# A change to a kernel

A Trainium2 kernel in Tile. Each change is traced through the code before it is run; then its result is given, and at the end why.

## The inputs

From the reference program:

~~~python
D_MODEL = 1024
BATCH = 1
SEQ = 512
DEPTH = 2
N_MIXERS = 2
N_HGRN_LAYERS = (DEPTH + 1) // 2
N_ATTN_LAYERS = DEPTH // 2
HGRN_EXPAND = 128
HGRN_HEADS = D_MODEL // HGRN_EXPAND
HGRN_KEY_DIM = HGRN_EXPAND
HGRN_VAL_DIM = D_MODEL // HGRN_HEADS
HGRN_QK_WIDTH = HGRN_HEADS * HGRN_KEY_DIM
HGRN_V_WIDTH = HGRN_HEADS * HGRN_VAL_DIM
HGRN_IN_WIDTH = 2 * HGRN_QK_WIDTH + 2 * HGRN_V_WIDTH
HGRN_CHUNK = 64
ATTN_HEAD_DIM = 128
DILATED_GROUPS = ((128, 1), (512, 4), (2048, 16))
HEADS_PER_GROUP = 4
N_GROUPS = len(DILATED_GROUPS)
ATTN_HEADS = HEADS_PER_GROUP * N_GROUPS
ATTN_WIDTH = ATTN_HEADS * ATTN_HEAD_DIM
ROPE_THETA = 10000.0
D_FF = ((8 * D_MODEL // 3 + 255) // 256) * 256
NORM_EPS = 1e-6
DEPTH_2 = 1
D_RNN = D_MODEL
RG_HEADS = 4
RG_BLOCK = D_RNN // RG_HEADS
RG_C = 8.0
CONV4_WIDTH = 4
D_CONV = D_MODEL
CONV3_WIDTH = 3
D_FF_2 = ((8 * D_MODEL + 3 * 256 - 1) // (3 * 256)) * 256
PLE_DIM = 256
EPS = 1e-6
W_IN = sum(IN_SPLITS)
_drawn_inputs = setup_inputs
def setup_inputs(seed=0):
    out = dict(first_inputs(seed))
    for name, value in second_inputs(seed + 1).items():
        if name != "x":
            out[name + "_2"] = value
    return out
def setup_inputs(seed=0):
    import zlib
    import numpy as np
    out = dict(_drawn_inputs(seed))
    spreads = {}
    factors = {'hgrn_out_norm': 3.08,
     'b_rg_r_2': 61.482,
     'b_rg_i_2': 32.893,
     'g_ple_2': 7.301,
     'norm_ffn': 3.586,
     'attn_w_qkv': 3.229,
     'attn_w_out': 3.226}
    for name, (base, spread) in spreads.items():
        noise = np.random.default_rng([zlib.crc32(name.encode()), seed]).standard_normal(out[name].shape)
        drawn = base * np.exp(spread * noise) if base else spread * noise
        out[name] = __import__('jax').numpy.asarray(drawn.astype(out[name].dtype))
    for name, factor in factors.items():
        out[name] = (out[name] * factor).astype(out[name].dtype)
    return out
~~~

## The kernel

This version passes the check below.

~~~python
from contextlib import ExitStack
import concourse.bass as bass
import concourse.tile as tile
from concourse import mybir
from concourse._compat import with_exitstack
F32 = mybir.dt.float32
F32R = mybir.dt.float32r
U8 = mybir.dt.uint8
AF = mybir.ActivationFunctionType
ALU = mybir.AluOpType
AX = mybir.AxisListType
P = 128
T = 512
NB = T // P
D = 1024
KD = D // P
DFF = 2816
KF = DFF // P
EPS = 1e-6
NEG = -1e30
HEADS = 8
DILS = (1, 4, 16)
ASCALE = 128 ** -0.5
_VEC = {}
_nv = 0
for _name, _n in (
    ("norm_mix", 16), ("norm_ffn", 16), ("lb", 24), ("final_norm", 8), ("g_mix", 8),
    ("conv4_w", 32), ("conv4_b", 8), ("b_r", 8), ("b_i", 8), ("lam", 8), ("conv3_w", 24),
    ("g_ffn", 8), ("g_ple", 8), ("g_final", 8), ("out_norm", 1),
):
    _VEC[_name] = (_nv, _n)
    _nv += _n
NVEC = _nv
def weave(*gens):
    live = [[g, 0, n] for g, n in gens]
    while live:
        e = min(live, key=lambda e: (e[1] + 0.5) / e[2])
        if next(e[0], live) is live:
            live.remove(e)
        e[1] += 1
def run(gen, steps=None):
    if steps is None:
        for _ in gen:
            pass
    else:
        for _ in range(steps):
            next(gen, None)
def chain(*gens):
    for g in gens:
        yield from g
@with_exitstack
def model(ctx: ExitStack, tc: tile.TileContext, a: dict, out: bass.AP):
    nc = tc.nc
    const = ctx.enter_context(tc.tile_pool(name="const", bufs=1))
    wp = ctx.enter_context(tc.tile_pool(name="wp", bufs=1))
    act = ctx.enter_context(tc.tile_pool(name="act", bufs=1))
    sm = ctx.enter_context(tc.tile_pool(name="sm", bufs=1))
    psp = ctx.enter_context(tc.tile_pool(name="psp", bufs=8, space=bass.MemoryType.PSUM))
    V, S, G, PE = nc.vector, nc.scalar, nc.gpsimd, nc.tensor
    def t2k(dt=F32, name="t"):
        return act.tile([P, T], dt, tag="t", name=name, bufs=57)
    def small(n, tag, bufs=2):
        return sm.tile([P, n], F32, tag=tag, name=tag, bufs=bufs)
    def psum(name="ps"):
        return psp.tile([P, T], F32, tag="ps", name=name)
    def f(x):
        return x.bitcast(F32)
    vec = const.tile([P, NVEC], F32, name="vec")
    nc.sync.dma_start(vec, a["vec"])
    h = [t2k(name="h") for _ in range(KD)]
    raw0 = [wp.tile([P, KD * P], F32, tag="raw", name="raw", bufs=3) for _ in range(2)]
    for k in range(KD):
        if k % 4 == 0:
            for i in range(2):
                c = slice(k * P, (k + 4) * P)
                nc.sync.dma_start(raw0[i][:, c], a["hgrn_fq"][0, :, i * KD * P + k * P:i * KD * P + (k + 4) * P])
                if i == 0 and k == 0:
                    nc.sync.dma_start(h[0], a["xT"][0])
        if k:
            nc.sync.dma_start(h[k], a["xT"][k])
    pin = tc.keep_in_program_order
    def par(name, i=0, n=1):
        o = _VEC[name][0] + i
        return vec[:, o:o + n]
    ident = const.tile([P, P], F32, name="ident")
    nc.sync.dma_start(ident, a["ident"])
    masks = const.tile([P, 7, 64], F32, name="masks")
    nc.sync.dma_start(masks, a["hmask"])
    ones = const.tile([P, P], F32, name="ones")
    G.memset(ones, 1.0)
    nhalf = const.tile([P, NB], F32, name="nhalf")
    G.memset(nhalf, -0.5)
    def weights(src, n, shape):
        size = shape[0] * shape[1]
        raw = wp.tile([P, n * size], F32, tag="raw", name="raw", bufs=3)
        if len(src.shape) == 3:
            nc.sync.dma_start(raw.rearrange("p (n x) -> p n x", n=n), src.rearrange("n p x -> p n x"))
        else:
            nc.sync.dma_start(raw, src)
        got = []
        for i in range(n):
            x = raw[:, i * size:(i + 1) * size]
            hi = wp.tile([P, size], F32R, tag="hi", name="whi", bufs=4)
            S.copy(hi, x)
            lo = wp.tile([P, size], F32R, tag="lo", name="wlo", bufs=4)
            V.tensor_sub(lo, x, f(hi))
            got.append([t.rearrange("p (k m) -> p k m", k=shape[0]) for t in (hi, lo)])
        return got
    def mm3(ps, wh, wl, xh, xl, start, stop):
        PE.matmul(ps, wh, xh, start=start, stop=False)
        PE.matmul(ps, wh, xl, start=False, stop=False)
        PE.matmul(ps, wl, xh, start=False, stop=stop)
    def group(items, xs, *cuts):
        n = len(xs)
        at = (0, *cuts, n)
        for lo, hi in zip(at[:-1], at[1:]):
            for ps, w in items:
                for k in range(lo, hi):
                    per = n // (len(w) // 2)
                    wh, wl = w[2 * (k // per):2 * (k // per) + 2]
                    mm3(ps, wh[:, k % per], wl[:, k % per], xs[k][0], xs[k][1], k == 0, k == n - 1)
                    yield
    def split(src, name="u"):
        hi = t2k(F32R, name + "h")
        S.copy(hi, src)
        lo = t2k(F32R, name + "l")
        V.tensor_sub(lo, src, f(hi))
        return hi, lo
    def split_scaled(src, scale, name="u", pin=lambda x: x):
        hi = t2k(F32R, name + "h")
        pin(S.activation(hi, src, AF.Copy, scale=scale))
        lo = t2k(F32R, name + "l")
        pin(V.scalar_tensor_tensor(lo, src, scale, f(hi), op0=ALU.mult, op1=ALU.subtract))
        return hi, lo
    def rstd_of(ss, n, tag, width):
        ms = small(width, tag + "m")
        V.tensor_scalar(ms, ss, 1.0 / n, EPS, op0=ALU.mult, op1=ALU.add)
        r = small(width, tag + "r")
        G.tensor_tensor(r, ms, nhalf[:, :width], op=ALU.pow)
        return r
    class Norm:
        def __init__(self, gains=None):
            self.gains, self.u, self.acc, self.pre, self.acc2 = gains, [], None, None, None
        def feed(self, k, x):
            self.part(k, x)
            self.square(x, k)
        def part(self, k, x):
            if self.gains is not None:
                self.u.append(split_scaled(x, self.gains[:, k:k + 1]))
        def add_square(self, acc, x, scale=1.0):
            sq = t2k(name="sq")
            S.activation(sq, x, AF.Square, scale=scale)
            if acc is None:
                return sq
            n = t2k(name="acc")
            V.tensor_add(n, acc, sq)
            return n
        def square(self, x, k):
            self.acc = self.add_square(self.acc, x)
            if self.pre is not None:
                self.acc2 = self.add_square(self.acc2, x, self.pre[:, k:k + 1])
        def total(self, acc):
            ps = psum("psn")
            for b in range(NB):
                PE.matmul(ps[:, b:b + 1], acc[:, b * P:(b + 1) * P], ones[:, 0:1], start=True, stop=True)
            return ps[:, 0:NB]
        def diag(self, r):
            dg = t2k(name="dg")
            for b in range(NB):
                V.tensor_scalar(dg[:, b * P:(b + 1) * P], ident, r[:, b:b + 1], None, op0=ALU.mult)
            return dg
        def mean(self):
            self.r = rstd_of(self.total(self.acc), D, "rms", NB)
            if self.pre is not None:
                v = small(NB, "rms_v")
                V.tensor_mul(v, self.total(self.acc2), self.r)
                v2 = small(NB, "rms_v2")
                V.tensor_mul(v2, v, self.r)
                r2 = rstd_of(v2, D, "rms2", NB)
                rr = small(NB, "rms_rr")
                V.tensor_mul(rr, self.r, r2)
                self.dg1, self.r = self.r, rr
            self.dg = self.diag(self.r)
        def spread(self, keep=True):
            ps = psum("psR")
            PE.matmul(ps, ones, self.dg, start=True, stop=True)
            if keep:
                self.R = t2k(name="R")
                S.copy(self.R, ps)
            else:
                self.R = ps
    def with_norm(gen, norm, wait=20, more=7):
        run(gen, wait)
        norm.mean()
        run(gen, more)
        norm.spread()
        run(gen)
    def add_to(hs, k, ps, nxt=None):
        n = t2k(name="h")
        V.tensor_add(n, hs[k], ps)
        hs[k] = n
        if nxt:
            nxt.feed(k, n)
    def scaled(ps, by, name):
        t = t2k(name=name)
        V.tensor_mul(t, ps, by)
        return t
    def hgrn(nxt):
        nm = Norm(par("norm_mix", 0, 8))
        w = [[wp.tile([P, KD * P], F32R, tag=t, name="w" + t, bufs=4) for t in ("hi", "lo")] for _ in range(2)]
        def part(i, k):
            c = slice(k * P, (k + 4) * P)
            pin(S.copy(w[i][0][:, c], raw0[i][:, c]))
            pin(V.tensor_sub(w[i][1][:, c], raw0[i][:, c], f(w[i][0][:, c])))
        for k in range(KD):
            if k % 4 == 0:
                part(0, k)
            nm.u.append(split_scaled(h[k], par("norm_mix", k), pin=pin))
            if k % 4 == 0:
                part(1, k)
        u = nm.u
        w = [[t.rearrange("p (k m) -> p k m", k=KD) for t in x] for x in w]
        ps2 = psum("psf"), psum("psq")
        run(group(list(zip(ps2, w)), u, *range(1, KD)))
        for k in range(KD):
            nm.square(h[k], k)
        lg = [par("lb", 8 * i, 8) for i in range(3)]
        mx = small(8, "lbm", 1)
        pin(V.tensor_max(mx, lg[0], lg[1]))
        mx2 = small(8, "lbm2", 1)
        V.tensor_max(mx2, mx, lg[2])
        e = small(24, "lbe", 1)
        for i in range(3):
            V.tensor_sub(e[:, 8 * i:8 * i + 8], lg[i], mx2)
        e2 = small(24, "lbe2", 1)
        S.activation(e2, e, AF.Exp)
        den = small(8, "lbd", 1)
        V.tensor_add(den, e2[:, 0:8], e2[:, 8:16])
        den2 = small(8, "lbd2", 1)
        V.tensor_add(den2, den, e2[:, 16:24])
        rec = small(8, "lbr", 1)
        V.reciprocal(rec, den2)
        lb = small(8, "lb", 1)
        V.tensor_mul(lb, e2[:, 0:8], rec)
        c2 = small(8, "c2", 1)
        V.tensor_scalar(c2, lb, -0.5, 0.5, op0=ALU.mult, op1=ALU.add)
        c1 = small(8, "c1", 1)
        V.tensor_add(c1, lb, c2)
        nc2 = small(8, "nc2", 1)
        V.tensor_scalar(nc2, c2, -1.0, None, op0=ALU.mult)
        mask4 = const.tile([P, 7, 256], U8, name="mask4")
        vals, gates, yTs = {}, {}, {}
        ys = [None] * HEADS
        def values(c):
            pss = [psum(f"psv{b}") for b in range(NB)]
            for kh in range(2):
                w = weights(a["hgrn_i"][c, kh], 2, (2, T))
                for k in range(4 * kh, 4 * kh + 4):
                    hi, lo = w[k // 2 % 2]
                    for b in range(NB):
                        uh, ul = (x[:, b * P:(b + 1) * P] for x in u[k])
                        PE.matmul(pss[b], uh, hi[:, k % 2, :], start=k == 0, stop=False)
                        PE.matmul(pss[b], uh, lo[:, k % 2, :], start=False, stop=False)
                        PE.matmul(pss[b], ul, hi[:, k % 2, :], start=False, stop=k == KD - 1)
                        yield
            for b in range(NB):
                v = t2k(name="v")
                S.activation(v, pss[b], AF.Copy, scale=nm.r[:, b:b + 1])
                vals[c, b] = v
        def right(x, m):
            return x.rearrange("p (n two m) -> p n two m", two=2, m=m)[:, :, 1, :]
        def left(x, m):
            return x.rearrange("p (n two m) -> p n two m", two=2, m=m)[:, :, 0, :]
        def front(hd, psf, psq):
            f1 = scaled(psf, nm.R, "f1")
            th = t2k(name="th")
            S.activation(th, f1, AF.Tanh, scale=0.5)
            fg = t2k(name="fg")
            V.tensor_scalar(fg, th, c2[:, hd:hd + 1], c1[:, hd:hd + 1], op0=ALU.mult, op1=ALU.add)
            kB = t2k(name="kB")
            V.tensor_scalar(kB, th, nc2[:, hd:hd + 1], c2[:, hd:hd + 1], op0=ALU.mult, op1=ALU.add)
            q1 = scaled(psq, nm.R, "q1")
            q = t2k(name="q")
            S.activation(q, q1, AF.Silu)
            return q, kB, fg
        heads = {}
        def head_qf(hd, done=True):
            w = weights(a["hgrn_fq"][hd], 2, (KD, P))
            psf = psum("psf")
            yield from group([(psf, w[0])], u)
            psq = psum("psq")
            yield from group([(psq, w[1])], u)
            heads[hd] = front(hd, psf, psq) if done else (psf, psq)
        def grow(A, kB, tot, m):
            n = T // (2 * m)
            tv = tot.rearrange("p (n two) -> p n two", two=2)
            V.tensor_mul(right(A, m), right(A, m), tv[:, :, 0:1].to_broadcast([P, n, m]))
            V.tensor_mul(left(kB, m), left(kB, m), tv[:, :, 1:2].to_broadcast([P, n, m]))
        def head_scores(hd):
            q, kB, fg = heads.pop(hd)
            ps = psum("psd")
            for b in range(NB):
                c = slice(b * P, (b + 1) * P)
                PE.matmul(ps[:, c], kB[:, c], q[:, c], start=True, stop=True)
            sc = t2k(name="sc")
            V.tensor_mul(sc.rearrange("p (b t) -> p b t", b=NB), ps.rearrange("p (b t) -> p b t", b=NB),
                         ident.unsqueeze(1).to_broadcast([P, NB, P]))
            A = t2k(name="A")
            V.tensor_mul(A, q, fg)
            yield
            tot = fg
            m = 1
            for lv in range(7):
                ps = psum("psl")
                for b in range(NB):
                    c = slice(b * P, (b + 1) * P)
                    PE.matmul(ps[:, b * 64:(b + 1) * 64].rearrange("p (n m) -> p n m", m=m), kB[:, c],
                              right(A[:, c], m), start=True, stop=True)
                grow(A, kB, tot, m)
                nt = sm.tile([P, T // (2 * m)], F32, tag=f"tot{lv}", name=f"tot{lv}", bufs=2)
                V.tensor_mul(nt, tot[:, 0::2], tot[:, 1::2])
                tot = nt
                V.copy_predicated(right(sc, m), mask4[:, lv].rearrange("p (n m) -> p n m", m=m),
                                  ps[:, 0:256].rearrange("p (n m) -> p n m", m=m))
                m *= 2
                yield
            psa = psum("psa")
            for i, (s, t) in enumerate(((0, 1), (2, 3))):
                PE.matmul(psa[:, i * P:(i + 1) * P], kB[:, s * P:(s + 1) * P], A[:, t * P:(t + 1) * P],
                          start=True, stop=True)
            grow(A, kB, tot, m)
            sa = act.tile([P, 2 * P], F32, tag="sa", name="sa", bufs=2)
            S.copy(sa, psa[:, 0:2 * P])
            yield
            psb = psum("psb")
            for s in range(2):
                PE.matmul(psb[:, s * 256:(s + 1) * 256], kB[:, s * P:(s + 1) * P], A[:, 256:512],
                          start=True, stop=True)
            sb = t2k(name="sb")
            S.copy(sb, psb)
            heads[hd] = sc, sa, sb
            yield
        def head_out(hd):
            sc, sa, sb = heads.pop(hd)
            c, o = divmod(hd, 4)
            vv = [vals[c, b][:, o * P:(o + 1) * P] for b in range(NB)]
            ps = psum("pso")
            def parts(t):
                got = [(sc[:, t * P:(t + 1) * P], t)]
                if t in (1, 3):
                    got.append((sa[:, (t // 2) * P:(t // 2 + 1) * P], t - 1))
                if t >= 2:
                    for s in range(2):
                        got.append((sb[:, s * 256 + (t - 2) * P:s * 256 + (t - 1) * P], s))
                return got
            ss = small(NB, "oss")
            sq = t2k(name="osq")
            for t in range(NB):
                got = parts(t)
                for i, (w, s) in enumerate(got):
                    PE.matmul(ps[:, t * P:(t + 1) * P], w, vv[s], start=i == 0, stop=i == len(got) - 1)
                yield
            for t in range(NB):
                S.activation(sq[:, t * P:(t + 1) * P], ps[:, t * P:(t + 1) * P], AF.Square, accum_out=ss[:, t:t + 1])
            rs = rstd_of(ss, P, "on", NB)
            y = t2k(name="y")
            V.tensor_mul(y.rearrange("p (b v) -> p b v", b=NB), ps.rearrange("p (b v) -> p b v", b=NB),
                         rs.unsqueeze(2).to_broadcast([P, NB, P]))
            yield
            yield
            pt = psum("pst")
            for b in range(NB):
                PE.transpose(pt[:, b * P:(b + 1) * P], y[:, b * P:(b + 1) * P], ident)
            yT = t2k(name="yT")
            S.activation(yT, pt, AF.Copy, scale=par("out_norm"))
            yTs[hd] = yT
            merge(hd)
            yield
        def gate(hd):
            w = weights(a["hgrn_g"][hd], 1, (KD, P))
            ps = psum("psg")
            yield from group([(ps, w[0])], u)
            g1 = scaled(ps, nm.R, "g1")
            gs = t2k(name="gs")
            S.activation(gs, g1, AF.Silu)
            gates[hd] = gs
            merge(hd)
        def merge(hd):
            if hd in yTs and hd in gates:
                z = t2k(name="z")
                V.tensor_mul(z, yTs.pop(hd), gates.pop(hd))
                ys[hd] = split(z, "y")
        with_norm(head_qf(1, False), nm, 6, 6)
        heads[0] = front(0, *ps2)
        heads[1] = front(1, *heads[1])
        pin(V.tensor_copy(mask4.rearrange("p l (b x) -> p l b x", b=NB), masks.unsqueeze(2).to_broadcast([P, 7, NB, 64])))
        weave((head_scores(0), 11), (head_scores(1), 11),
              (chain(values(0), head_qf(2), head_qf(3), values(1)), 96))
        weave((head_scores(2), 11), (head_scores(3), 11), (chain(head_out(0), head_out(1)), 14),
              (chain(head_qf(4), head_qf(5), gate(0), gate(1)), 48))
        weave((head_scores(4), 11), (head_scores(5), 11), (chain(head_out(2), head_out(3)), 14),
              (chain(head_qf(6), head_qf(7), gate(2), gate(3)), 48))
        weave((head_scores(6), 11), (head_scores(7), 11), (chain(head_out(4), head_out(5)), 14),
              (chain(*[gate(i) for i in range(4, 8)]), 32))
        last = chain(head_out(6), head_out(7))
        items = []
        for mp in range(2):
            w = weights(a["hgrn_out"][mp], 2, (KD, P))
            items += [(psum("psm"), w[i]) for i in range(2)]
        class Ys:
            def __len__(self):
                return KD
            def __getitem__(self, k):
                return ys[k]
        weave((group(items, Ys(), KD - 2), 32), (last, 19))
        for m in range(4):
            add_to(h, m, items[m][0], nxt)
        for mp in range(2, 4):
            w = weights(a["hgrn_out"][mp], 2, (KD, P))
            for i in range(2):
                ps = psum("psm")
                run(group([(ps, w[i])], ys))
                add_to(h, 2 * mp + i, ps, nxt)
    def ffn(hs, nm, w_in, w_down, nxt, between=None):
        u = nm.u
        hid = []
        def hidden(psg, psu):
            g1 = scaled(psg, nm.R, "g1")
            gs = t2k(name="gs")
            S.activation(gs, g1, AF.Silu)
            u1 = scaled(psu, nm.R, "u1")
            z = t2k(name="hid")
            V.tensor_mul(z, u1, gs)
            hid.append(z)
        items = []
        for j in range(2):
            w = weights(a[w_in][j], 2, (KD, P))
            items += [(psum("psgu"), w[i]) for i in range(2)]
        with_norm(group(items, u, 4), nm)
        for j in range(2):
            hidden(items[2 * j][0], items[2 * j + 1][0])
        first = {}
        for j in range(2, KF):
            w = weights(a[w_in][j], 2, (KD, P))
            psg, psu = psum("psg"), psum("psu")
            run(group([(psg, w[0])], u))
            run(group([(psu, w[1])], u))
            if j == KF - 1:
                for k in range(2):
                    first[k] = split(hid[k], "hd")
            hidden(psg, psu)
        due = []
        for mh in range(2):
            pss = [psum(f"psd{i}") for i in range(4)]
            w = {}
            for k in range(KF):
                if k % 4 == 0:
                    n = min(2, (KF - k) // 2)
                    got = weights(a[w_down][mh, k // 2:k // 2 + n], n, (2, T))
                    for i in range(n):
                        w[k // 2 + i] = got[i]
                hi, lo = w[k // 2]
                xh, xl = first.pop(k, None) or split(hid[k], "hd")
                for m in range(4):
                    c = slice(m * P, (m + 1) * P)
                    mm3(pss[m], hi[:, k % 2, c], lo[:, k % 2, c], xh, xl, k == 0, k == KF - 1)
                if due and k % 3 == 2:
                    add_to(hs, *due.pop(0), nxt)
            due += [(4 * mh + m, pss[m]) for m in range(4)]
            if mh == 0:
                for k in range(2):
                    first[k] = split(hid[k], "hd")
                if between:
                    between()
        for m, ps in due:
            add_to(hs, m, ps)
        for m, _ in due:
            nxt.part(m, hs[m])
        for m, _ in due:
            nxt.square(hs[m], m)
    def attention(nm, nxt):
        ropes = const.tile([P, 2, T], F32, name="ropes")
        pin(nc.sync.dma_start(ropes, a["rope"]))
        amask = const.tile([P, 3, P], F32, name="amask")
        pin(nc.sync.dma_start(amask, a["amask"]))
        maskr = const.tile([P, 3, P], F32R, name="maskr")
        pin(S.copy(maskr, amask))
        identr = const.tile([P, P], F32R, name="identr")
        pin(S.copy(identr, ident))
        u = nm.u
        def order(x, dil):
            return x.rearrange("p (j r) -> p r j", r=dil)
        def roped(ps, dil, name):
            t1 = t2k(name="t1")
            V.tensor_mul(t1, ps, cs[0])
            t2 = t2k(name="t2")
            V.tensor_mul(t2[0:64], ps[64:128], cs[1][64:128])
            V.tensor_mul(t2[64:128], ps[0:64], cs[1][0:64])
            o = t2k(name=name)
            V.tensor_add(o.rearrange("p (r j) -> p r j", r=dil), order(t1, dil), order(t2, dil))
            return o
        cs, qk, pr, st = [], {}, {}, {}
        def pair(j):
            w = weights(a["attn_qk"][j], 2, (KD, P))
            return [(psum("psqk"), w[i]) for i in range(2)]
        def rope_pair(j, items):
            qk[j] = roped(items[0][0], DILS[j // 4], "Q"), roped(items[1][0], DILS[j // 4], "K")
        def pairs(g):
            for j in range(4 * g, 4 * g + 4):
                items = pair(j)
                yield from group(items, u)
                rope_pair(j, items)
        def by_head(x):
            return x.rearrange("p (h s) -> p h s", h=4)
        def scores(g):
            for b in range(NB):
                st[g, b] = sm.tile([P, 2, 4], F32, tag=f"st{g}{b}", name=f"st{g}{b}")
                units = [(b, 0 if g < 2 else 2)] + ([(b - 1, 1)] if g == 0 and b else [])
                pss = []
                for s, mk in units:
                    ps = psum("pss")
                    PE.matmul(by_head(ps), identr, maskr[:, mk].unsqueeze(1).to_broadcast([P, 4, P]),
                              start=True, stop=False)
                    for i in range(4):
                        q, k = qk[4 * g + i]
                        PE.matmul(ps[:, i * P:(i + 1) * P], q[:, b * P:(b + 1) * P], k[:, s * P:(s + 1) * P],
                                  start=False, stop=i == 3)
                    pss.append(ps)
                    yield
                m, l = st[g, b][:, 0, :], st[g, b][:, 1, :]
                V.reduce_max(m, by_head(pss[0]), axis=AX.X)
                if len(units) > 1:
                    m2 = small(4, "mx2")
                    V.reduce_max(m2, by_head(pss[1]), axis=AX.X)
                    V.tensor_max(m, m, m2)
                nb = small(4, "nb")
                V.tensor_scalar(nb, m, -ASCALE, None, op0=ALU.mult)
                ls = [l] + [small(4, "l2") for _ in units[1:]]
                for (s, _), ps, ll in zip(units, pss, ls):
                    p = t2k(name="prob")
                    for i in range(4):
                        S.activation(p[:, i * P:(i + 1) * P], ps[:, i * P:(i + 1) * P], AF.Exp, scale=ASCALE,
                                     bias=nb[:, i:i + 1], accum_out=ll[:, i:i + 1])
                    pr.setdefault((g, b), []).append((s, p))
                if len(units) > 1:
                    V.tensor_add(l, l, ls[1])
        ctok = {}
        def stats():
            nat = {}
            for w in range(2):
                for g, dil in enumerate(DILS):
                    ps = psum("psst")
                    for b in range(NB):
                        PE.transpose(ps[0:4, b * P:(b + 1) * P], st[g, b][:, w, :], ident)
                    nat[w, g] = t2k(name="nat")[0:4]
                    S.copy(nat[w, g].rearrange("p (j r) -> p j r", r=dil), ps[0:4].rearrange("p (r j) -> p j r", r=dil))
                    yield
            top = t2k(name="top")[0:4]
            V.tensor_max(top, nat[0, 0], nat[0, 1])
            V.tensor_max(top, top, nat[0, 2])
            den = t2k(name="den")[0:4]
            for g in range(3):
                V.tensor_sub(nat[0, g], nat[0, g], top)
                S.activation(nat[0, g], nat[0, g], AF.Exp, scale=ASCALE)
                V.tensor_mul(nat[1, g], nat[1, g], nat[0, g])
            V.tensor_add(den, nat[1, 0], nat[1, 1])
            V.tensor_add(den, den, nat[1, 2])
            for _ in range(12):
                yield
            ps = psum("psc")
            for w in range(2):
                for g, dil in enumerate(DILS):
                    x = nat[0, g] if w == 0 else den
                    if dil > NB:
                        y = t2k(name="nato")[0:4]
                        S.copy(y.rearrange("p (r j) -> p r j", r=dil), order(x, dil))
                        x, dil = y, 1
                    x = order(x, dil)
                    for b in range(NB):
                        c = 4 * (12 * w + NB * g + b)
                        xx = x[:, b, :] if dil == NB else x[:, 0, b * P:(b + 1) * P]
                        PE.transpose(ps[:, c:c + 4], xx, ident[0:4, 0:4])
                    yield
            rec = small(48, "rec", 1)
            V.reciprocal(rec, ps[:, 48:96])
            ct = small(48, "ctok", 1)
            V.tensor_mul(ct, ps[:, 0:48], rec)
            ctok[0] = ct
        vt = {}
        def values():
            for hp in range(6):
                w = weights(a["attn_v"][hp], 2, (KD, P))
                for i in range(2):
                    hd = 2 * hp + i
                    dil = DILS[hd // 4]
                    ps = psum("psv")
                    yield from group([(ps, w[i])], u)
                    vf = t2k(name="vf")
                    V.tensor_mul(vf.rearrange("p (r j) -> p r j", r=dil), order(ps, dil), order(nm.R, dil))
                    late.append((hd, vf))
                    if len(late) > 1:
                        turn()
            turn()
        late = []
        def turn():
            hd, vf = late.pop(0)
            pt = psum("psvt")
            for b in range(NB):
                PE.transpose(pt[:, b * P:(b + 1) * P], vf[:, b * P:(b + 1) * P], ident)
            v = t2k(name="vt")
            S.copy(v, pt)
            vt[hd] = v
        os = [None] * 12
        def outs(g):
            dil = DILS[g]
            pts = {}
            for b in range(NB):
                for s, p in pr.pop((g, b)):
                    x = t2k(name="pn")
                    c = ctok[0][:, (g * NB + b) * 4:(g * NB + b) * 4 + 4]
                    V.tensor_mul(by_head(x), by_head(p), c.unsqueeze(2).to_broadcast([P, 4, P]))
                    pt = psum("pspt")
                    for i in range(4):
                        PE.transpose(pt[:, i * P:(i + 1) * P], x[:, i * P:(i + 1) * P], ident)
                    y = t2k(name="pT")
                    S.copy(y, pt)
                    pts.setdefault(b, []).append((s, y))
                    yield
            for i in range(4):
                ps = psum("pso")
                v = vt.pop(4 * g + i)
                for b in range(NB):
                    for n, (s, y) in enumerate(pts[b]):
                        PE.matmul(ps[:, b * P:(b + 1) * P], v[:, s * P:(s + 1) * P],
                                  y[:, i * P:(i + 1) * P], start=n == 0, stop=n == len(pts[b]) - 1)
                src = ps.rearrange("p (r j) -> p j r", r=dil)
                oh = t2k(F32R, "oh")
                S.copy(oh.rearrange("p (j r) -> p j r", r=dil), src)
                ol = t2k(F32R, "ol")
                V.tensor_sub(ol.rearrange("p (j r) -> p j r", r=dil), src, f(oh).rearrange("p (j r) -> p j r", r=dil))
                os[4 * g + i] = oh, ol
                yield
        items = pair(0) + pair(1)
        with_norm(group(items, u, 4), nm)
        for i in range(2):
            cs.append(t2k(name="cs"))
            V.tensor_mul(cs[i], ropes[:, i, :], nm.R)
        for j in range(2):
            rope_pair(j, items[2 * j:2 * j + 2])
        for j in range(2, 4):
            items = pair(j)
            run(group(items, u))
            rope_pair(j, items)
        weave((pairs(1), 64), (scores(0), 7))
        weave((pairs(2), 64), (scores(1), 4))
        vg = values()
        sg = chain(scores(2), stats(), outs(0), outs(1))
        run(vg, 3)
        weave((vg, 93), (sg, 4 + 24 + 11 + 8))
        class Os:
            def __len__(self):
                return 12
            def __getitem__(self, k):
                return os[k]
        items = []
        for m in range(2):
            w = weights(a["attn_out"][m], 2, (6, P))
            items.append((psum("psm"), w[0] + w[1]))
        weave((group(items, Os(), 8), 24), (outs(2), 10))
        for m in range(2):
            add_to(h, m, items[m][0], nxt)
        for m in range(2, KD):
            w = weights(a["attn_out"][m], 2, (6, P))
            ps = psum("psm")
            run(group([(ps, w[0] + w[1])], os))
            add_to(h, m, ps, nxt)
    def hybrid_norm():
        gg = small(8, "gg", 1)
        V.tensor_mul(gg, par("final_norm", 0, 8), par("g_mix", 0, 8))
        n = Norm(gg)
        n.pre = par("final_norm", 0, 8)
        return n
    def hybrid(n1, nxt):
        lam = par("lam", 0, 8)
        ab = small(8, "sp_a", 1)
        pin(V.tensor_scalar(ab, lam, -1.0, None, op0=ALU.mult))
        V.tensor_tensor(ab, ab, lam, op=ALU.min)
        z = small(8, "sp_z", 1)
        pin(S.activation(z, ab, AF.Exp))
        d = small(8, "sp_d", 1)
        V.tensor_scalar(d, z, 2.0, None, op0=ALU.add)
        V.reciprocal(d, d)
        w = small(8, "sp_w", 1)
        V.tensor_mul(w, z, d)
        w2 = small(8, "sp_w2", 1)
        V.tensor_mul(w2, w, w)
        s = small(8, "sp_s", 1)
        G.memset(s, 2.0 / 17)
        for n in (15, 13, 11, 9, 7, 5, 3, 1):
            V.tensor_mul(s, s, w2)
            V.tensor_scalar(s, s, 2.0 / n, None, op0=ALU.add)
        V.tensor_mul(s, s, w)
        neg = small(8, "sp_n", 1)
        V.tensor_scalar(neg, lam, -1.0, 0.0, op0=ALU.mult, op1=ALU.max)
        sp2 = small(8, "sp2", 1)
        V.tensor_add(sp2, s, neg)
        V.tensor_scalar(sp2, sp2, 2.0, None, op0=ALU.mult)
        sp4 = small(8, "sp4", 1)
        V.tensor_scalar(sp4, sp2, -2.0, None, op0=ALU.mult)
        hb = small(16, "hb", 1)
        V.tensor_scalar(hb[:, 0:8], par("b_r", 0, 8), 0.5, None, op0=ALU.mult)
        V.tensor_scalar(hb[:, 8:16], par("b_i", 0, 8), 0.5, None, op0=ALU.mult)
        u = n1.u
        fac = {}
        def stream(name, c):
            w = weights(a["w2_" + name][c], 2, (KD, P))
            return [(psum("ps_" + name), w[i]) for i in range(2)]
        def go(name, c):
            items = stream(name, c)
            run(group(items, u))
            return [ps for ps, _ in items]
        xc, us, hs = {}, {}, {}
        def padded(name):
            xp = act.tile([P, T + 4], F32, tag="xp", name=name, bufs=2)
            G.memset(xp[:, 0:4], 0.0)
            return xp
        def rnn_in(c, pss):
            for i in range(2):
                j = 2 * c + i
                xp = padded("xp")
                V.tensor_mul(xp[:, 4:T + 4], pss[i], fac["R"])
                y = t2k(name="xc")
                V.tensor_scalar(y, xp[:, 4:T + 4], par("conv4_w", 24 + j), par("conv4_b", j),
                                op0=ALU.mult, op1=ALU.add)
                for k in range(3):
                    V.scalar_tensor_tensor(y, xp[:, 1 + k:T + 1 + k], par("conv4_w", 8 * k + j), y,
                                           op0=ALU.mult, op1=ALU.add)
                xc[j] = y
                us[j] = split(y, "xc")
        def gates(c):
            w = weights(a["w2_rg"][c], 2, (2, 2 * P))
            tg = []
            for which in range(2):
                hi, lo = w[which]
                for i in range(2):
                    ps = psum("ps_rg")
                    for k in range(2):
                        cc = slice(i * P, (i + 1) * P)
                        mm3(ps, hi[:, k, cc], lo[:, k, cc], us[2 * c + k][0], us[2 * c + k][1], k == 0, k == 1)
                    t = t2k(name="tg")
                    j = 2 * c + i
                    S.activation(t, ps, AF.Tanh, scale=0.5, bias=hb[:, 8 * which + j:8 * which + j + 1])
                    tg.append(t)
            tps, das = [], []
            for i in range(2):
                j = 2 * c + i
                tp = t2k(name="tp")
                S.activation(tp, tg[i], AF.Tanh, scale=sp2[:, j:j + 1], bias=sp2[:, j:j + 1])
                tps.append(tp)
                da = t2k(name="da")
                S.activation(da, tg[i], AF.Exp, scale=sp4[:, j:j + 1], bias=sp4[:, j:j + 1])
                das.append(da)
            for i in range(2):
                S.activation(tps[i], tps[i], AF.Sqrt, scale=0.25)
            for i in range(2):
                j = 2 * c + i
                gx = t2k(name="gx")
                V.scalar_tensor_tensor(gx, tg[2 + i], 1.0, xc.pop(j), op0=ALU.add, op1=ALU.mult)
                V.scalar_tensor_tensor(tps[i], das[i], 1.0, tps[i], op0=ALU.add, op1=ALU.mult)
                V.tensor_mul(gx, gx, tps[i])
                hs[j] = t2k(name="hs")
                V.tensor_tensor_scan(hs[j], das[i], gx, 0.0, op0=ALU.mult, op1=ALU.add)
                us.pop(j)
        def conv_in(pc, px, c):
            got = []
            for i in range(2):
                j = 2 * c + i
                c1 = scaled(pc[i], fac["RS"], "c1")
                xp = padded("cx")
                V.tensor_mul(xp[:, 4:T + 4], px[i], c1)
                y = t2k(name="cv")
                V.tensor_scalar(y, xp[:, 4:T + 4], par("conv3_w", 16 + j), None, op0=ALU.mult)
                for k in range(2):
                    V.scalar_tensor_tensor(y, xp[:, 2 + k:T + 2 + k], par("conv3_w", 8 * k + j), y,
                                           op0=ALU.mult, op1=ALU.add)
                V.tensor_mul(y, y, fac["R"])
                got.append(y)
            return got
        ms = [None] * 8
        rx0, cc0 = stream("rnn_x", 0), stream("conv_c", 0)
        g = chain(group(rx0 + cc0, u, 4))
        run(g, 20)
        n1.mean()
        run(g, 9)
        n1.spread()
        run(g)
        fac["R"] = n1.R
        fac["RS"] = t2k(name="RS")
        V.tensor_mul(fac["RS"], fac["R"], fac["R"])
        rx1, cx0 = stream("rnn_x", 1), stream("conv_x", 0)
        run(group(rx1 + cx0, u))
        rnn_in(0, [ps for ps, _ in rx0])
        pc = [ps for ps, _ in cc0]
        px = [ps for ps, _ in cx0]
        rnn_in(1, [ps for ps, _ in rx1])
        for c in range(4):
            cv = conv_in(pc, px, c)
            pb = go("conv_b", c)
            for i in range(2):
                V.tensor_mul(cv[i], pb[i], cv[i])
            gates(c)
            pg = go("gate_conv", c)
            for i in range(2):
                g1 = scaled(pg[i], fac["R"], "g1")
                S.activation(g1, g1, AF.Tanh, scale=0.5)
                V.scalar_tensor_tensor(cv[i], g1, 1.0, cv[i], op0=ALU.add, op1=ALU.mult)
            if c < 2:
                rnn_in(c + 2, go("rnn_x", c + 2))
            py = go("rnn_y", c)
            yr = []
            for i in range(2):
                y1 = scaled(py[i], fac["R"], "y1")
                S.activation(y1, y1, AF.Gelu_apprx_tanh)
                V.tensor_mul(y1, y1, hs.pop(2 * c + i))
                yr.append(y1)
            pr = go("gate_rnn", c)
            for i in range(2):
                g1 = scaled(pr[i], fac["R"], "g2")
                S.activation(g1, g1, AF.Tanh, scale=0.5)
                V.scalar_tensor_tensor(yr[i], g1, 1.0, yr[i], op0=ALU.add, op1=ALU.mult)
                m = t2k(name="mg")
                V.tensor_add(m, yr[i], cv[i])
                V.tensor_scalar(m, m, 0.5, None, op0=ALU.mult)
                ms[2 * c + i] = split(m, "mg")
            if c < 3:
                pc = go("conv_c", c + 1)
                px = go("conv_x", c + 1)
        dg = n1.diag(n1.dg1)
        ps = psum("psR1")
        PE.matmul(ps, ones, dg, start=True, stop=True)
        x2 = []
        for k in range(KD):
            n = t2k(name="x2")
            V.scalar_tensor_tensor(n, h[k], par("final_norm", k), ps, op0=ALU.mult, op1=ALU.mult)
            x2.append(n)
        items = []
        for mp in range(2):
            w = weights(a["w2_out"][mp], 2, (KD, P))
            items += [(psum("psm"), w[i]) for i in range(2)]
        run(group(items, ms, 6))
        for m in range(4):
            add_to(x2, m, items[m][0], nxt)
        for mp in range(2, 4):
            w = weights(a["w2_out"][mp], 2, (KD, P))
            for i in range(2):
                ps = psum("psm")
                run(group([(ps, w[i])], ms))
                add_to(x2, 2 * mp + i, ps, nxt)
        return x2
    pt = []
    def ple_in():
        for k in range(2):
            p = t2k(name="p")
            pin(nc.sync.dma_start(p, a["pT"][k]))
            pt.append(split(p, "p"))
    def ple(x, nm, nxt):
        wpl = []
        for half in range(2):
            wh, wl = weights(a["w_ple"][half], 1, (2, T))[0]
            for m in range(4):
                ps = psum("pspl")
                for k in range(2):
                    c = slice(m * P, (m + 1) * P)
                    mm3(ps, wh[:, k, c], wl[:, k, c], pt[k][0], pt[k][1], k == 0, k == 1)
                e = t2k(name="pe")
                S.activation(e, ps, AF.Copy, scale=0.5)
                wpl.append(e)
        def merge(m, ps):
            g1 = scaled(ps, nm.R, "g1")
            S.activation(g1, g1, AF.Tanh, scale=0.5)
            e = t2k(name="ge")
            V.scalar_tensor_tensor(e, g1, 1.0, wpl[m], op0=ALU.add, op1=ALU.mult)
            n = t2k(name="h")
            V.tensor_add(n, x[m], e)
            x[m] = n
            nxt.feed(m, n)
        items = []
        for mp in range(2):
            w = weights(a["w_ple_gate"][mp], 2, (KD, P))
            items += [(psum("psgt"), w[i]) for i in range(2)]
        with_norm(group(items, nm.u, 4), nm, 10, 6)
        for m in range(4):
            merge(m, items[m][0])
        for mp in range(2, 4):
            w = weights(a["w_ple_gate"][mp], 2, (KD, P))
            for i in range(2):
                ps = psum("psgt")
                run(group([(ps, w[i])], nm.u))
                merge(2 * mp + i, ps)
    n_ffn0 = Norm(par("norm_ffn", 0, 8))
    hgrn(n_ffn0)
    n_att = Norm(par("norm_mix", 8, 8))
    ffn(h, n_ffn0, "ffn_in0", "ffn_down0", n_att)
    n_ffn1 = Norm(par("norm_ffn", 8, 8))
    attention(n_att, n_ffn1)
    n_hyb = hybrid_norm()
    ffn(h, n_ffn1, "ffn_in1", "ffn_down1", n_hyb)
    n_ffn2 = Norm(par("g_ffn", 0, 8))
    x = hybrid(n_hyb, n_ffn2)
    n_ple = Norm(par("g_ple", 0, 8))
    ffn(x, n_ffn2, "gate_up2", "down2", n_ple, ple_in)
    n_fin = Norm()
    ple(x, n_ple, n_fin)
    n_fin.mean()
    n_fin.spread(keep=False)
    for k in range(KD):
        o = t2k(name="o")
        V.scalar_tensor_tensor(o, x[k], par("g_final", k), n_fin.R, op0=ALU.mult, op1=ALU.mult)
        (nc.sync if k % 2 else nc.scalar).dma_start(out[k], o)
def _cols(w, mc=P, n=2):
    k, m = w.shape
    return w.reshape(k // P, P, m // (n * mc), n, mc).transpose(2, 1, 3, 0, 4).reshape(m // (n * mc), P, -1)
def _rows(w, mc, kt):
    k, n = w.shape
    return w.reshape(k // (P * kt), kt, P, n // mc, mc).transpose(3, 0, 2, 1, 4).reshape(n // mc, k // (P * kt), P, -1)
def _pairs(w1, w2):
    import numpy as np
    k, n = w1.shape
    w = np.stack([w1.reshape(k, n // P, P), w2.reshape(k, n // P, P)], axis=2).reshape(k, 2 * n)
    return _cols(w)
def _vec(v):
    v = v.reshape(-1, P)
    return v.T
def _constants():
    import numpy as np
    ident = np.eye(P, dtype=np.float32)
    s, t = np.arange(P)[:, None], np.arange(P)[None, :]
    hmask = np.zeros((P, 7, 64), np.float32)
    for lv in range(7):
        m = 1 << lv
        rt = np.array([x for x in range(P) if (x // m) % 2])[None, :]
        hmask[:, lv] = ((s // (2 * m) == rt // (2 * m)) & ((s // m) % 2 == 0)).astype(np.float32)
    q, k = s, t
    am = np.stack([k <= q, k >= q, (k // 32 == q // 32) & (k <= q)], axis=1)
    amask = np.where(am, np.float32(0), np.float32(NEG)).astype(np.float32)
    inv = (1.0 / (np.float32(10000.0) ** (np.arange(0, P, 2, dtype=np.float32) / np.float32(P)))).astype(np.float32)
    ang = inv[:, None] * np.arange(T, dtype=np.float32)[None, :]
    c, sn = np.cos(ang).astype(np.float32), np.sin(ang).astype(np.float32)
    rope = np.stack([np.concatenate([c, c]), np.concatenate([sn, -sn])], axis=1)
    return {"ident": ident, "hmask": hmask, "amask": amask, "rope": rope}
def _arrays(i):
    import numpy as np
    g = {}
    g["xT"] = i["x"][0].T.reshape(KD, P, T)
    g["pT"] = i["p_2"][0, 0].T.reshape(2, P, T)
    w = i["hgrn_w_in"][0]
    q, fg, v, gt = (w[:, n * D:(n + 1) * D] for n in range(4))
    g["hgrn_fq"] = _pairs(fg, q)
    g["hgrn_i"] = _rows(v, T, 4)
    g["hgrn_g"] = _cols(gt, n=1)
    g["hgrn_out"] = _cols(i["hgrn_w_out"][0])
    w = i["attn_w_qkv"][0]
    n = w.shape[1] // 3
    g["attn_qk"] = _pairs(w[:, :n], w[:, n:2 * n])
    g["attn_v"] = _cols(w[:, 2 * n:])
    g["attn_out"] = _cols(i["attn_w_out"][0], n=1)
    for l in range(2):
        g[f"ffn_in{l}"] = _pairs(i["ffn_w_in"][l][:, :DFF], i["ffn_w_in"][l][:, DFF:])
        g[f"ffn_down{l}"] = _rows(i["ffn_w_down"][l], T, 2)
    w = i["w_in_2"][0]
    for n, name in enumerate(("rnn_x", "rnn_y", "conv_b", "conv_c", "conv_x", "gate_rnn", "gate_conv")):
        g["w2_" + name] = _cols(w[:, n * D:(n + 1) * D])
    rg = np.concatenate([i["w_rg_r_2"][0], i["w_rg_i_2"][0]], axis=2)
    g["w2_rg"] = np.stack([_cols(x, 2 * P)[0] for x in rg])
    g["w2_out"] = _cols(i["w_out_2"][0])
    g["gate_up2"] = _pairs(i["w_gate_up_2"][0][:, :DFF], i["w_gate_up_2"][0][:, DFF:])
    g["down2"] = _rows(i["w_down_2"][0], T, 2)
    g["w_ple_gate"] = _cols(i["w_ple_gate_2"][0])
    g["w_ple"] = _rows(i["w_ple_2"][0], T, 2)[:, 0]
    src = {
        "norm_mix": i["norm_mix"], "norm_ffn": i["norm_ffn"], "lb": i["hgrn_lb_logits"],
        "final_norm": i["final_norm"], "g_mix": i["g_mix_2"], "conv4_w": i["conv4_w_2"], "conv4_b": i["conv4_b_2"],
        "b_r": i["b_rg_r_2"], "b_i": i["b_rg_i_2"], "lam": i["lru_lambda_2"], "conv3_w": i["conv3_w_2"],
        "g_ffn": i["g_ffn_2"], "g_ple": i["g_ple_2"], "g_final": i["g_final_2"], "out_norm": i["hgrn_out_norm"],
    }
    g["vec"] = np.concatenate([_vec(src[n]) for n in _VEC], axis=1)
    g.update(_constants())
    return {n: np.ascontiguousarray(x) for n, x in g.items()}
def kernel(**inputs):
    import numpy as np
    import concourse.bacc as bacc
    from concourse.bass_utils import run_bass_kernel_spmd
    nc = bacc.Bacc("TRN2", target_bir_lowering=False, num_devices=1)
    host = _arrays({n: np.asarray(x) for n, x in inputs.items()})
    arrays, args = {}, {}
    for n, x in host.items():
        arrays[f"in_{n}"] = x
        args[n] = nc.dram_tensor(f"in_{n}", x.shape, mybir.dt.from_np(x.dtype), kind="ExternalInput").ap()
    out = nc.dram_tensor("out_0", (KD, P, T), F32, kind="ExternalOutput").ap()
    with tile.TileContext(nc) as tc:
        model(tc, args, out)
    r = run_bass_kernel_spmd(nc, [arrays], core_ids=[0])
    got = r.results[0]["out_0"]
    return np.ascontiguousarray(got.reshape(D, T).T)[None]
~~~

## The check

Each version is built for the chip and then run in the instruction-level simulator with its race detector on. The run must end, and the outputs must be finite and agree with the reference within bounds. A version can fail by a data race, a semaphore race, a deadlock, NaN or inf, wrong values, a read of memory that it has not written, or a refusal by the build. The simulator fills memory that was never written with NaN and refuses most reads of bytes that still belong to an earlier tile. Tile gives a tile its slot at its first write; tiles of one tag take their slots in the order in which the code first writes them, while other ready work may be reordered; a deadlock over slots is found when the kernel is built. The race detector takes semaphore waits and drains, with what follows from them, as order. Queue order serves between TensorE's matmuls and transposes, except in the row-tile case below; on another engine it does not order a compute instruction's write after an earlier compute instruction's read, whatever the distance. It also counts as data races, when nothing orders them, two engines on one PSUM bank and 32-partition quadrant, reads included; two matmuls from different row tiles of one tiling mode into one bank and quadrant; and two Pool instructions in which different Q7 cores both read or both write the same 16 partitions, the cores being counted from each operand's start partition. A wait on an engine's compute instruction covers its earlier compute instructions. Most reads of SBUF or PSUM bytes last written under another tensor's name are refused, padding included.

## Change 1, to the kernel above

~~~diff
--- before.py
+++ after.py
@@ -45,6 +45,9 @@
     else:
         for _ in range(steps):
             next(gen, None)
+def until(gen, steps):
+    for _ in range(steps):
+        yield next(gen)
 def chain(*gens):
     for g in gens:
         yield from g
@@ -390,12 +393,13 @@
                 z = t2k(name="z")
                 V.tensor_mul(z, yTs.pop(hd), gates.pop(hd))
                 ys[hd] = split(z, "y")
-        with_norm(head_qf(1, False), nm, 6, 6)
+        qf2 = head_qf(2)
+        with_norm(chain(head_qf(1, False), until(qf2, 14)), nm, 16, 6)
         heads[0] = front(0, *ps2)
         heads[1] = front(1, *heads[1])
         pin(V.tensor_copy(mask4.rearrange("p l (b x) -> p l b x", b=NB), masks.unsqueeze(2).to_broadcast([P, 7, NB, 64])))
         weave((head_scores(0), 11), (head_scores(1), 11),
-              (chain(values(0), head_qf(2), head_qf(3), values(1)), 96))
+              (chain(qf2, values(0), head_qf(3), values(1)), 82))
         weave((head_scores(2), 11), (head_scores(3), 11), (chain(head_out(0), head_out(1)), 14),
               (chain(head_qf(4), head_qf(5), gate(0), gate(1)), 48))
         weave((head_scores(4), 11), (head_scores(5), 11), (chain(head_out(2), head_out(3)), 14),
@@ -787,6 +791,7 @@
                 got.append(y)
             return got
         ms = [None] * 8
+        x2 = []
         rx0, cc0 = stream("rnn_x", 0), stream("conv_c", 0)
         g = chain(group(rx0 + cc0, u, 4))
         run(g, 20)
@@ -832,17 +837,17 @@
                 V.tensor_add(m, yr[i], cv[i])
                 V.tensor_scalar(m, m, 0.5, None, op0=ALU.mult)
                 ms[2 * c + i] = split(m, "mg")
+            if c == 1:
+                dg = n1.diag(n1.dg1)
+                ps = psum("psR1")
+                PE.matmul(ps, ones, dg, start=True, stop=True)
+                for k in range(KD):
+                    n = t2k(name="x2")
+                    V.scalar_tensor_tensor(n, h[k], par("final_norm", k), ps, op0=ALU.mult, op1=ALU.mult)
+                    x2.append(n)
             if c < 3:
                 pc = go("conv_c", c + 1)
                 px = go("conv_x", c + 1)
-        dg = n1.diag(n1.dg1)
-        ps = psum("psR1")
-        PE.matmul(ps, ones, dg, start=True, stop=True)
-        x2 = []
-        for k in range(KD):
-            n = t2k(name="x2")
-            V.scalar_tensor_tensor(n, h[k], par("final_norm", k), ps, op0=ALU.mult, op1=ALU.mult)
-            x2.append(n)
         items = []
         for mp in range(2):
             w = weights(a["w2_out"][mp], 2, (KD, P))
~~~

### Trace

1. The diff, hunk by hunk.
- Hunk 1 adds `until(gen, steps)`, which forwards `steps` yields of another generator. It touches no buffer.
- Hunk 2 creates `qf2 = head_qf(2)`, chains 14 of its steps behind `head_qf(1, False)` inside `with_norm`, and moves `wait` from 6 to 16. The remainder of `qf2` goes ahead of `values(0)`, and the weave weight goes from 96 to 82. It touches tags `ps` (8 slots), `raw` (3), `hi` and `lo` (4 each), `t` (57), and `nm.R`, `heads[1]`, `heads[2]`.
- Hunk 3 moves `x2 = []` above the loop over `c`.
- Hunk 4 moves `dg`, `psR1` and the eight `x2` tiles into trip `c == 1`. It touches `t`, `ps`, `n1.dg1` and `h[k]`.

2. Generator counts. `group` yields once per `k`, so one item over `u` gives 8 yields and `head_qf` gives 16. `values` yields 2 × 4 × 4 = 32. The old weight is 32 + 16 + 16 + 32 = 96, matching the constant. The new weight is 2 + 32 + 16 + 32 = 82, also matching. Can `next(gen)` in `until` hit an exhausted generator? It is called 14 times on a generator with 16 yields, so `qf2` stays suspended after `psq` step `k = 5`.

3. `with_norm(..., 16, 6)` by hand.
- `run(gen, 16)` issues all of head 1: `psf` k = 0..7, `psq` k = 0..7.
- `norm.mean()` reads `self.acc`, complete since `nm.square(h[k], k)` ran for all eight `k` earlier. It writes `psn`, `r` and `dg`.
- `run(gen, 6)`: the first `next` resumes head 1 and executes `heads[hd] = ... (psf, psq)`, then loads head 2's weights and issues `psf` k = 0..5.
- `norm.spread()` writes `psR` and `self.R`.
- `run(gen)` issues `psf` k = 6, 7 and `psq` k = 0..5, giving 6 + 8 = 14.
Is `heads[1]` set before `front(1, *heads[1])`? Yes, at step 17. Does `front(2, ...)` read `nm.R` before it exists? It runs only on the third `next` of the weave's chain, after `spread`.

4. PSUM slots in hgrn. Order of first writes: `ps2` (2), head 1 (2), `psn`, head 2 `psf`, `psR`, head 2 `psq`. That is 8 with no release needed. `psn` is released after `V.tensor_scalar(ms, ss, ...)`, `psR` after `S.copy(self.R, ps)`, and four more after `front(0)` and `front(1)`, none of which allocates PSUM.
Weave keys: the chain has 0.5/82, 1.5/82, 2.5/82 = 0.030 and 3.5/82 = 0.043, all below 0.5/11 = 0.045. So `psq` k = 6, 7 come first, then `front(2)` with the first `values(0)` matmul into `psv0`, then `psv1`, and only then `psd` of head 0. Held afterwards: four `psv` tiles plus the short-lived `psd` and `psl` tiles. Head 2's pair is released by the two `scaled` reads, which need only `t` slots. Eight slots suffice.

5. Open accumulation groups. The `psR` matmul has `start=True` while head 2's `psf` group is open, and `psd` and `psl` start while the `psv` groups are open. The Trainium skill, page "PSUM — Partial Sum Buffer", states that a first matmul clears the written-bits only over its own bank and quadrants. Each `psum()` tile is `[P, 512]` fp32, 2 KiB per partition, one whole bank, so live tiles do not share bits. Head 2's `psq` keeps `start` at `k == 0` and `stop` at `k == 7` across the suspension, since both flags come from `group`. All these matmuls use 128 rows, so no row tiles are involved.

6. Weight slots. `hi` order: two for head 0, two for head 1, two for head 2, then two per `values(0)` half. Head 2's pair needs head 0's slots, whose last readers are the `ps2` matmuls, issued before everything here. `values(0)` at `kh = 0` needs head 1's slots, last read in the first 16 steps. At `kh = 1` it needs head 2's slots, last read by `psq` k = 7, which `chain(qf2, values(0), ...)` issues first. With `values(0)` first this would be tighter, but the chain puts `qf2` in front. For `raw`: `raw0` takes 2, head 1 takes the third, and head 2 takes a `raw0` slot freed by `part(0, 4)`. Every wait points at earlier work.

7. Tag `t` in hgrn. Standing tiles: `h` 8, `u` 16, `R` 1, for 25. After `front(0)` and `front(1)` there are 6 more, and `front(2)` leaves 3 with up to 3 transients: at most 37. Mid-weave, each scoring head holds at most `q`, `kB`, `fg`, `sc`, `A`: 25 + 10 + 3 + 4 `vals` = 42. At the end of the weave: 25 + 8 `vals` + 6 (heads 2, 3) + 8 (`kB`, `A`, `sc`, `sb` twice) = 47, plus 3 transients. All are below 57. `heads[3]` and `vals[1, b]` are set before the second weave, because `weave` drops a generator only on exhaustion.

8. Hunk 4, data. `n1.dg1` is the `rmsr` tile from `rstd_of(self.total(self.acc), D, "rms", NB)` in `n1.mean()`, run before the loop. The next `rmsr` write is in `n_ffn2.mean()`, after `hybrid`. `diag` writes all four 128-column blocks of `dg` before `PE.matmul(ps, ones, dg, start=True, stop=True)`. `h[k]` was finished by the preceding `ffn`, and nothing in `hybrid` rewrites it. `if c == 1` fires once, so `x2` has 8 entries for `add_to(x2, m, ...)`. Does the new `ps`, `n` or `k` clobber a live name? The loop body uses `pc`, `px`, `pb`, `pg`, `py`, `pr`; `go` and `gates` have their own locals. The `scalar_tensor_tensor` is on VectorE with one SBUF tensor, one PSUM tensor and a pointer scalar, which respects the limit of one PSUM tensor input. Only VectorE reads `psR1`, after the matmul.

9. Hunk 4, slots. At the end of `c == 1`: `h` 8, `u` 16, `R` and `RS` 2, `ms[0..3]` 8, and `xc` with `us` for j = 4..7 at 3 each, 12. That totals 46. `dg` makes 47 and is released after the matmul. Each `x2[k]` is the last reader of `h[k]`, so the count rises by one at a time and returns to 46. Trips 2 and 3 carry eight `x2` tiles in place of eight `h` tiles, leaving their counts unchanged. In PSUM, both `pr` tiles are released by `scaled(pr[i], ...)`. Even with them held, `pr` 2 + `psR1` 1 + `pc` 2 + `px` 2 = 7 of 8. The removed block held no manual waits; all order comes from tile dependencies.

10. The body of `tc.keep_in_program_order` is not printed. The pinned `mask4` copy reads only `masks` and is traced after `front(1)`.

11. Weighing. No arithmetic changed; only issue order and tile lifetimes moved. No count exceeds its pool, every moved read has an earlier writer, and no slot wait points forward. The riskiest new access is head 2's open `psq` group with all eight PSUM tiles written. It is closed by `chain(qf2, values(0), ...)`, which finishes that group first, and by `heads[0] = front(0, *ps2)`, which frees banks without needing one. The remaining risk is a slot deadlock from scheduling. The forecast is a pass.

Verdict before the run: it passes the check (chance of passing: 90 in 100).

### Result

The version passed the check.

## Why change 1 passed

A near version deadlocked:

~~~text
DeadlockException: Deadlock detected!
Tile xp_10273 (needed by I-10274, InstMemset from kernel.py::729) is waiting for a slot of tag 'xp' (without tag= or offset=, a tile's tag is its name) of pool 'act' (bufs=2); all of that tag's slots are held by xp_10249, xp_10261.
Tile psR_357 (needed by I-358, InstMatmult from kernel.py::189) is waiting for a slot of tag 'ps' of pool 'psp' (bufs=8); all of that tag's slots are held by psf_146, psf_261, psq_147, psq_286, psv0_325, psv1_326, psv2_327, psv3_328.
Tile whi_770 (needed by I-771, InstTensorCopy from kernel.py::107) is waiting for a slot of tag 'hi' of pool 'wp' (bufs=4); all of that tag's slots are held by whi_542, whi_546, whi_654, whi_658.
[cut]
~~~

From that version to this one:

~~~diff
--- before.py
+++ after.py
@@ -394,11 +394,11 @@
                 V.tensor_mul(z, yTs.pop(hd), gates.pop(hd))
                 ys[hd] = split(z, "y")
-        va = values(0)
-        with_norm(chain(head_qf(1, False), until(va, 10)), nm, 16, 6)
+        qf2 = head_qf(2)
+        with_norm(chain(head_qf(1, False), until(qf2, 14)), nm, 16, 6)
         heads[0] = front(0, *ps2)
         heads[1] = front(1, *heads[1])
         pin(V.tensor_copy(mask4.rearrange("p l (b x) -> p l b x", b=NB), masks.unsqueeze(2).to_broadcast([P, 7, NB, 64])))
         weave((head_scores(0), 11), (head_scores(1), 11),
-              (chain(va, head_qf(2), head_qf(3), values(1)), 86))
+              (chain(qf2, values(0), head_qf(3), values(1)), 82))
         weave((head_scores(2), 11), (head_scores(3), 11), (chain(head_out(0), head_out(1)), 14),
               (chain(head_qf(4), head_qf(5), gate(0), gate(1)), 48))
~~~

The deciding place is tag `ps` (8 slots) inside `with_norm(chain(head_qf(1, False), until(qf2, 14)), nm, 16, 6)`. The `ps2` pair and head 1's pair stay held until `front` runs `scaled(psf, nm.R, "f1")` and `scaled(psq, nm.R, "q1")`. Those reads need `nm.R`, which needs a slot for `psR` in `spread()`. The deciding rule comes from the code and Tile's slot order: a slot is taken at the first write, in program order per tag, so tiles written before `psR` and freed only after it must number at most 7.

Here the six steps before `spread()` are head 2's `psf`, k = 0..5, which is one bank. That makes 5 held, and `psn` is freed by `rstd_of` without `nm.R`. `psR` finds a slot, and head 2's `psq` comes after it.

In the near version those six steps belong to `values(0)`. Its loop `for b in range(NB)` writes all four `pss[b]` in the first four steps, so 4 + 4 = 8 slots are held. The message shows this: `psR_357` waits on `psf_146, psf_261, psq_147, psq_286` and `psv0_325` to `psv3_328`. The first four wait for `nm.R`, and the `psv` tiles are read only at the end of `values(0)`, by `S.activation(v, pss[b], ...)`, whose `v` tiles have tag `t` and so are first written after `self.R`, which is copied from `psR`. The `xp` and `hi` waits are likely consequences. That version yielded no program.

The trace in hindsight. Steps 3 and 4 decided it: they placed `psR` seventh among 8 first writes to tag `ps`, so `nm.R` is reachable before any release.

Step 5's clause "All these matmuls use 128 rows" holds, since every operand there spans 128 partitions. The counts 96, 82, 14 and 46 also hold, and 42 and 47 hold as upper bounds. 

Step 11 named head 2's open `psq` group as the riskiest access; the near run shows the sharper one was the slot for `psR`. Step 10 rested on the unprinted `tc.keep_in_program_order`. The build settles the closing doubt about a slot deadlock. A chip run: not run.

To carry over. When matmul work is pulled ahead of an instruction that needs a slot of a shared PSUM tag, list the tiles first written before it that can only be freed by its result or by later work. That count must stay below `bufs`, where later work means work that cannot be scheduled ahead of that instruction; other ready work may be reordered.
